# A change to a kernel

A Trainium2 kernel in Tile. Each change is traced through the code before it is run; then its result is given, and at the end why.

## The inputs

From the reference program:

~~~python
D_MODEL = 1024
BATCH = 1
SEQ = 512
DEPTH = 2
N_MIXERS = 4
RMS_EPS = 1e-6
LN_EPS = 1e-5
NEG_INF = -1e30
BIG = 1e9
D_FF = -(-8 * D_MODEL // (3 * 256)) * 256
CONV_WIDTH = 31
NSA_HEAD_DIM = 64
NSA_HEADS = D_MODEL // NSA_HEAD_DIM
NSA_KV_GROUPS = 4
NSA_CMP_BLOCK = 32
NSA_CMP_STRIDE = 16
NSA_SLC_BLOCK = 64
NSA_TOP_N = 16
NSA_LOCAL_BLOCKS = 2
NSA_WINDOW = 512
NSA_Q_CHUNK = 32
NSA_PROJ = NSA_HEADS * NSA_HEAD_DIM + 6 * NSA_KV_GROUPS * NSA_HEAD_DIM + 3 * NSA_HEADS
ROPE_THETA = 500000.0
ROPE_DIMS = NSA_HEAD_DIM // 4
S5_GROUP = 16
S5_STATE = 64
S5_N_GROUPS = D_MODEL // S5_GROUP
POOL_WINDOWS = (2, 4, 8, 16)
POOL_GROUP = D_MODEL // len(POOL_WINDOWS)
kernel_name = 'hybrid_conv_nsa_s5_pool_trunk'
~~~

The reference program's inputs, by name, type and shape:

~~~text
x: float32 [1, 512, 1024]
positions: int32 [512]
norm_mix: float32 [2, 1024]
norm_ffn: float32 [2, 1024]
ffn_w_in: float32 [2, 1024, 5632]
ffn_w_out: float32 [2, 2816, 1024]
conv_w_in: float32 [1, 1024, 2048]
conv_b_in: float32 [1, 2048]
conv_w_dw: float32 [1, 31, 1024]
conv_b_dw: float32 [1, 1024]
conv_ln_g: float32 [1, 1024]
conv_ln_b: float32 [1, 1024]
conv_w_out: float32 [1, 1024, 1024]
nsa_w_in: float32 [1, 1024, 2608]
nsa_q_gain: float32 [1, 64]
nsa_k_gain: float32 [1, 3, 64]
nsa_cmp_pos: float32 [1, 2, 32, 64]
nsa_cmp_w1: float32 [1, 2, 2048, 64]
nsa_cmp_b1: float32 [1, 2, 64]
nsa_cmp_w2: float32 [1, 2, 64, 64]
nsa_w_out: float32 [1, 1024, 1024]
s5_lam_re: float32 [0, 64, 64]
s5_lam_im: float32 [0, 64, 64]
s5_log_step: float32 [0, 64]
s5_b_re: float32 [0, 64, 64, 16]
s5_b_im: float32 [0, 64, 64, 16]
s5_c_re: float32 [0, 64, 16, 64]
s5_c_im: float32 [0, 64, 16, 64]
s5_d: float32 [0, 1024]
s5_w_glu: float32 [0, 1024, 2048]
s5_b_glu: float32 [0, 2048]
pool_w: float32 [0, 4, 256, 256]
pool_scale: float32 [0, 1024]
~~~

## The kernel

This version passes the check below. Parts that the changes do not touch are left out, as marked.

~~~python
import math
from contextlib import ExitStack
import numpy as np
import concourse.bass as bass
import concourse.tile as tile
from concourse import mybir
from concourse._compat import with_exitstack
F32 = mybir.dt.float32
F32R = mybir.dt.float32r
BF16 = mybir.dt.bfloat16
I32 = mybir.dt.int32
AF = mybir.ActivationFunctionType
ALU = mybir.AluOpType
AX = mybir.AxisListType
PSUM = bass.MemoryType.PSUM
P = 128
T = 512
D = 1024
NK = 8
FF = 2816
NF = 22
DH = 64
TAPS = 31
NCMP = 31
NEG = -1e30
RMS_EPS = 1e-6
LN_EPS = 1e-5
SCALE = DH ** -0.5
NGRP = 4
REP = 4
V_NM0, V_NF0, V_NM1, V_NF1 = 0, 8, 16, 24
V_BA, V_BG, V_BDW, V_LNG, V_LNB = 32, 40, 48, 56, 64
V_QG, V_QGP, V_KG, V_KGP = 72, 73, 74, 77
V_CB = 80
V_INVF, V_SGN, V_ISR, V_NISR = 82, 83, 84, 85
NVEC = 86
C_ID = 0
C_CADD = 128
C_CMUL = C_CADD + 256
NCST = C_CMUL + 128
N_MASK = 0
N_VM = 128
N_SEL = N_VM + 256
N_ST = N_SEL + 64
N_E = N_ST + 12
NNSA = N_E + 768
# ... lines 47 to 53 stand in the diff
TAB_K = 0
PRELOAD = True
SUM_V = (0, 3)
NSA_HOOKS = ("", "", "a", "b", "", "", "", "lc")
LOADQ = "sync"
FIN7 = 7
FINA = True
UF_BUFS = 3
BAND_BUFS = 3
BAND_V = (3,)
QV_ORDER = (0, 1, 2, 3, 4, 5, 6, 7, 8, 9)
MIDS = {4: ("k2",), 5: ("k3",), 6: ("k4",), 7: ("k5",)}
POSTS = {4: ("qy0", "m"), 5: ("o",), 7: ("n0",)}
VHOOKS = ((("qy1", "n1"), ("n2", "n3"), ("p", "p0", "p1")), (("p2",), (), ()))
LATE = ("p3",)
# ... lines 69 to 76 stand in the diff
PMB = 4
Q2B = 3
STB = 3
SCB = 1
WARMS = {3: 3, 6: 9, 7: 4, "t": 2, "m": 7, "r": 9}
EVAC_V = ((), (1, 3))
W_AT = (6, 12)
FFN_H = (5, 7)
STK_P = (0,)
OUT_N = 256
OHA = 4
OLAG = 0
SPLIT = {7: 2}
SHARE = {3: 8}
EH = 2
T1B = 1
QA_TAG = "qsq"
VW = (304, 256)
def _two_pi_pieces():
    rest, out = 2.0 * math.pi, []
    for _ in range(4):
        e = math.floor(math.log2(rest))
        q = 2.0 ** (e - 4)
        piece = math.floor(rest / q) * q
        out.append(piece)
        rest -= piece
    out.append(float(np.float32(rest)))
    return out
@with_exitstack
def trunk(ctx: ExitStack, tc: tile.TileContext, A, out):
    nc = tc.nc
    cst = ctx.enter_context(tc.tile_pool(name="cst", bufs=1))
    xp = ctx.enter_context(tc.tile_pool(name="xp", bufs=1))
    wp = ctx.enter_context(tc.tile_pool(name="wp", bufs=3))
# ... lines 111 to 114 left out
    def nm(s):
        cnt[0] += 1
        return f"{s}_{cnt[0]}"
    units = []
    def add(name, i, cols):
        units.append((A[name][i], cols))
# ... lines 121 to 155 left out
    def after(a, b):
        if b is not None:
            tc.add_manual_dep(a.ins, b.ins.name, mybir.DependencyInfo(
                mybir.DependencyClass.NoSync, mybir.DependencyReason.DATA), reason="order")
        return a
# ... lines 161 to 165 left out
        t = wp.tile([P, 1024], F32, tag="wr", name=f"wr{i}")
        nc.sync.dma_start(t[:, :cols], ap)
        raws[i] = t
    def w_hi(i):
# ... lines 170 to 173 left out
        hi = wp.tile([P, 1024], F32R, tag="wh", name=f"wh{i}", bufs=2)
        lo = wp.tile([P, 1024], F32R, tag="wl", name=f"wl{i}", bufs=2)
        after(nc.scalar.activation(hi[:, :cols], raws[i][:, :cols], AF.Copy), pin.get(AF))
        split[i] = (hi, lo)
    def w_lo(i=None):
        i = state["next"] if i is None else i
        if i in los or i >= len(units):
            return
        cols = units[i][1]
        hi, lo = split[i]
        after(nc.vector.tensor_tensor(lo[:, :cols], raws[i][:, :cols], hi[:, :cols], ALU.subtract), pin.get(ALU))
        los.add(i)
    def next_w(ahead=True):
        i = state["next"]
        w_hi(i)
        w_lo(i)
        state["next"] += 1
        if ahead:
            w_hi(i + 1)
        for k in range(i, i + 4):
            w_dma(k)
        return split[i]
    zb = cst.tile([P, T], BF16, name="zb")
    nc.vector.memset(zb, 0.0)
    if PRELOAD:
        dummy = cst.tile([P, 1], F32, name="dummy")
        nc.scalar.activation(dummy, zb[:, :1], AF.Copy)
    vec = cst.tile([P, NVEC], F32, name="vec")
    nc.sync.dma_start(vec, A["vec"])
    x = [xp.tile([P, T], F32, tag=f"x{m}", name=f"x{m}") for m in range(NK)]
    for m in range(NK):
        nc.sync.dma_start(x[m], A["xT"][m])
        if m in (0, 2, 4):
            w_dma(m // 2)
    npe = len(PE_CONV)
    cx0 = ExitStack()
# ... lines 210 to 219 stand in the diff
        return vec[:, col:col + n]
    ones1 = cst.tile([P, 1], F32, name="ones1")
    nc.gpsimd.memset(ones1, 1.0 / D)
    onesb = cst.tile([P, P], F32, name="onesb")
    nc.gpsimd.memset(onesb, 1.0 / D)
    halfpi = cst.tile([P, 1], F32, name="halfpi")
    nc.gpsimd.memset(halfpi, math.pi / 2)
    def mm3(ps, wh, wl, xh, xl, first, last):
        nc.tensor.matmul(ps, wh, xh, start=first, stop=False)
        nc.tensor.matmul(ps, wh, xl, start=False, stop=False)
        nc.tensor.matmul(ps, wl, xh, start=False, stop=last)
    def rsqrt(pool, a, rows, n, tag, eng=None):
        y = pool.tile([rows, n], F32, tag=tag + "y", name=nm("rsy"), bufs=1)
        t = pool.tile([rows, n], F32, tag=tag + "t", name=nm("rst"), bufs=1)
        nc.vector.tensor_scalar(t.bitcast(I32), a.bitcast(I32), 1, None, ALU.logical_shift_right)
        nc.vector.tensor_scalar(y.bitcast(I32), t.bitcast(I32), -1.0, float(0x5F3759DF), ALU.mult, ALU.add)
        for _ in range(3):
            if eng is nc.gpsimd:
                eng.tensor_tensor(t, y, y, ALU.mult)
                eng.tensor_tensor(t, t, a, ALU.mult)
                eng.tensor_scalar(t, t, -0.5, 1.5, ALU.mult, ALU.add)
                eng.tensor_tensor(y, y, t, ALU.mult)
                continue
            nc.vector.scalar_tensor_tensor(t, y, -0.5, y, ALU.mult, ALU.mult)
            nc.vector.tensor_tensor(t, t, a, ALU.mult)
            nc.vector.scalar_tensor_tensor(y, t, 1.5, y, ALU.add, ALU.mult)
        return y
    def warm(ps, n, behind=None):
        for _ in range(n):
            after(nc.tensor.matmul(ps, zb[:, :P], zb, start=True, stop=True), behind)
    hh, hl = [None] * NK, [None] * NK
    def split_x(m, gcol):
# ... lines 252 to 254 left out
        nc.scalar.activation(hh[m], x[m], AF.Copy, scale=g)
        nc.vector.scalar_tensor_tensor(hl[m], x[m], g, hh[m], ALU.mult, ALU.subtract)
    def sum_x(m, acc, eng=None, on_v=False):
# ... lines 258 to 260 left out
        else:
            nc.scalar.activation(sq, x[m], AF.Square)
# ... lines 263 to 272 left out
        ps = pool.tile([P, T], F32, tag=tag, name=nm("ssq"))
# ... lines 274 to 278 left out
    def norm_b(r, pool, tag):
        ps2 = pool.tile([P, T], F32, tag=tag, name=nm("rbc"))
        for t in range(4):
            nc.tensor.matmul(ps2[:, t * P:(t + 1) * P], r[:, t:t + 1].to_broadcast([P, P]), ident,
                             start=True, stop=True)
        R = tp.tile([P, T], F32, tag="Rb", name=nm("Rb"), bufs=1)
        nc.scalar.activation(R, ps2, AF.Copy)
        return R
    def proj_start(pool, tag, xh, xl, hooks=None, pre=None):
# ... lines 288 to 291 left out
        for i in range(4):
            wh, wl = next_w()
            for k2 in range(2):
                k = 2 * i + k2
                if pre and k + 1 < NK:
                    pre(k + 1)
                for m in range(4):
                    c = slice(k2 * T + m * P, k2 * T + (m + 1) * P)
                    mm3(pss[m], wh[:, c], wl[:, c], xh[k], xl[k], k == 0, k == NK - 1)
# ... lines 301 to 305 left out
    def proj_tile(pool, tag, xh=None, xl=None, mid=None):
        xh, xl = xh or hh, xl or hl
        ps = pool.tile([P, T], F32, tag=tag, name=nm("pp"))
        wh, wl = next_w()
        for k in range(NK):
            c = slice(k * P, (k + 1) * P)
            mm3(ps, wh[:, c], wl[:, c], xh[k], xl[k], k == 0, k == NK - 1)
# ... lines 313 to 317 left out
    def conv_module():
        acc = new_acc()
        with ExitStack() as cx:
            cp = cx.enter_context(tc.tile_pool(name="cp", bufs=1, side="right"))
            ct = cx.enter_context(tc.tile_pool(name="ct", bufs=2, side="right"))
            pa = cx.enter_context(tc.tile_pool(name="pa", bufs=1, space=PSUM))
            px = ExitStack()
            pm = px.enter_context(tc.tile_pool(name="pm", bufs=4, space=PSUM))
            pc = px.enter_context(tc.tile_pool(name="pc", bufs=2, space=PSUM))
            warm(pc.tile([P, T], F32, tag="pc", name="warm"), WARM0)
            u = [cp.tile([P, 32 + T], F32, tag=f"u{i}", name=f"u{i}") for i in range(NK)]
            for i in range(NK):
                nc.gpsimd.memset(u[i][:, :32], 0.0)
            vch = [t[:, 32:] for t in u]
            vt = [None] * NK
            band = {}
            def make_band(j, eng, late=False):
                t = cp.tile([P, 320, 16], F32, tag="bd", bufs=BAND_BUFS, name=f"bd{j}")
                b_ = eng.tensor_tensor(t, i16[:, None, :].to_broadcast([P, 320, 16]),
                                       wtab[:, j, :].unsqueeze(2).to_broadcast([P, 320, 16]), ALU.mult)
                if late:
                    tc.keep_in_program_order(b_)
                band[j] = t
            pend = [pm.tile([P, T], F32, tag="pm", name=nm("pp")) for _ in range(2)]
            for k in range(NK):
                split_x(k, V_NM0)
                if k % 2 == 0:
                    wh, wl = next_w()
                if k == TAB_K:
                    load_tables()
                for m in range(2):
                    c = slice(k % 2 * 256 + m * P, k % 2 * 256 + (m + 1) * P)
                    mm3(pend[m], wh[:, c], wl[:, c], hh[k], hl[k], k == 0, k == NK - 1)
                sum_x(k, acc, nc.gpsimd, k in SUM_V)
            for n in range(BAND_BUFS):
                if n in BAND_V:
                    with tc.high_priority(offset=BAND_OFF):
                        make_band(n, nc.vector)
                else:
                    make_band(n, nc.gpsimd, n == 0)
            R = norm_b(norm_a(acc, pa, "pa"), pa, "pa")
            last = {}
            def glu(i, pA, pG):
# ... lines 361 to 367 stand in the diff
                    ar, gr = (z.rearrange("p (t r) -> p t r", r=8) for z in (ar, gr))
                else:
                    dst = u[i][:, 32:]
                last["glu"] = nc.vector.scalar_tensor_tensor(dst, ar, v(V_BA + i), gr, ALU.add, ALU.mult)
            def wtap(i, j):
                return wdw[:, i * TAPS + j:i * TAPS + j + 1]
            def conv_dve(i):
                c = pc.tile([P, T], F32, tag="pc", name=f"cv{i}")
                nc.vector.tensor_scalar(c, u[i][:, 2:2 + T], wtap(i, 0), v(V_BDW + i), ALU.mult, ALU.add)
                for j in range(1, TAPS):
                    dst = vch[i] if j == TAPS - 1 else c
                    last["dve"] = nc.vector.scalar_tensor_tensor(dst, u[i][:, 2 + j:2 + j + T], wtap(i, j), c,
                                                                 ALU.mult, ALU.add)
                vt[i] = vch[i]
            def conv_share(i):
                c = sh["part", i] = pc.tile([P, T], F32, tag="pc", name=f"cs{i}")
                for j in range(TAPS - SHARE[i], TAPS):
                    first = j == TAPS - SHARE[i]
                    z = nc.vector.scalar_tensor_tensor(c, u[i][:, 2 + j:2 + j + T], wtap(i, j), sh["s"] if first else c,
                                                       ALU.mult, ALU.subtract if first else ALU.add)
                    if first:
                        after(z, last["dve"])
            def conv_pool(i):
                c = cp.tile([P, T], F32, tag=f"cq{i}", name=f"cq{i}")
                nc.gpsimd.tensor_scalar(c, u[i][:, 2:2 + T], wtap(i, 0), v(V_BDW + i), ALU.mult, ALU.add)
                for j in range(1, TAPS - SHARE.get(i, 0)):
                    t = ct.tile([P, T], F32, tag="ptap", bufs=3, name=nm("ptap"))
                    nc.scalar.activation(t, u[i][:, 2 + j:2 + j + T], AF.Copy, scale=wtap(i, j))
                    nc.gpsimd.tensor_tensor(c, c, t, ALU.add)
                vt[i] = c
            def views():
                z = tc.dram_tile([8, P, 64], F32, name=nm("swap"))
                return z.rearrange("r p t -> p r t"), z.rearrange("r (c g) t -> (r c) g t", g=8)
            def conv_pe_load(i):
                f = cp.tile([P, 8, 68], F32, tag="uf", bufs=UF_BUFS, name=f"uf{i}")
                nc.gpsimd.memset(f[:, :, :4], 0.0)
                chan, phase = views()
                nc.sync.dma_start(chan, u[i][:, 32:].rearrange("p (r t) -> p r t", r=8))
                nc.sync.dma_start(f[:, :, 4:], phase)
                return f
# ... lines 408 to 413 stand in the diff
                    for g in range(n):
                        for s in range(5):
                            for e in range(EH):
                                m = 8 // EH
                                b = (5 * (g0 + g) + s) * 8 + m * e
                                w = band[j][:, b:b + m, :].rearrange("p a b -> p (a b)")
                                last["conv"] = nc.tensor.matmul(
# ... lines 421 to 495 stand in the diff
                if i in PE_CONV:
                    ups[i] = conv_pe_load(i)
                else:
                    with tc.high_priority(offset=-100000):
                        (conv_dve if i in DVE_CONV else conv_pool)(i)
# ... lines 501 to 513 stand in the diff
            for i in range(1, NK):
                pA = proj_tile(pm, "pm")
                glu(i - 1, *pend)
                after_glu(i - 1)
                pG = proj_tile(pm, "pm")
                pend = (pA, pG)
                at(i)
            glu(NK - 1, *pend)
            after_glu(NK - 1)
            at(8)
            rs = ln_rows()
            px.close()
            po = cx.enter_context(tc.tile_pool(name="po", bufs=6, space=PSUM, reuse_waits="tile"))
            ah, al = [], []
            def ln_out(i):
                nc.vector.tensor_tensor(vch[i], vch[i], rs, ALU.mult)
                y = ct.tile([P, T], F32, tag="A", bufs=3, name=f"lny{i}")
                if i == 0:
                    box["a"] = [cp.tile([P, NK, T], F32R, tag="bd", bufs=BAND_BUFS, name=f"a{s}") for s in range(2)]
                h_, l_ = (z[:, i, :] for z in box["a"])
                for z in (h_, y):
                    nc.scalar.activation(z, vch[i], AF.Silu, scale=v(V_LNG + i), bias=v(V_LNB + i))
                nc.vector.tensor_tensor(l_, y, h_, ALU.subtract)
                ah.append(h_)
                al.append(l_)
            box = {}
            pss = proj_start(po, "po", ah, al, pre=ln_out)
            acc = new_acc()
            for m in range(NK):
                ps = pss[m] if m < 4 else proj_tile(po, "po", ah, al)
                nc.vector.tensor_tensor(x[m], x[m], ps, ALU.add)
                finish_x(m, V_NF0, acc, FINA and fin(m))
        return acc
    def ffn(acc, gnext):
        with ExitStack() as cx:
            fp = cx.enter_context(tc.tile_pool(name="fp", bufs=1, side="right", reuse_waits="tile"))
            ft = cx.enter_context(tc.tile_pool(name="ft", bufs=2, side="right", reuse_waits="tile"))
            pm = cx.enter_context(tc.tile_pool(name="fpm", bufs=6, space=PSUM, reuse_waits="tile"))
            pa = cx.enter_context(tc.tile_pool(name="fpa", bufs=2, space=PSUM, reuse_waits="tile"))
            box = {}
            def norm_1():
                box["r"] = norm_a(acc, pa, "pa")
            def norm_2():
                box["R"] = norm_b(box["r"], pa, "pa")
            pss = proj_start(pm, "pm", hh, hl, {FFN_H[0]: norm_1, FFN_H[1]: norm_2})
            R = box["R"]
            ah, al = [], []
            def act(f, pG, pU):
# ... lines 562 to 569 left out
                nc.scalar.activation(h_, y, AF.Copy)
                nc.vector.tensor_tensor(l_, y, h_, ALU.subtract)
# ... lines 572 to 575 left out
            for f in range(2, NF):
                pG = proj_tile(pm, "pm")
                pU = proj_tile(pm, "pm")
                act(f, pG, pU)
            acc = new_acc() if gnext is not None else None
            for m in range(NK):
                ps = pm.tile([P, T], F32, tag="pm", name=nm("fo"))
                for b, n in ((0, 8), (8, 8), (16, 6)):
                    wh, wl = next_w()
                    for k in range(n):
                        c = slice(k * P, (k + 1) * P)
# ... lines 587 to 591 left out
                else:
                    n = OUT_N if m == NK - 1 else T
# ... lines 594 to 597 left out
    def rope_tables():
# ... lines 599 to 601 left out
        nc.gpsimd.dma_start(pos, A["positions"].partition_broadcast(P))
# ... lines 603 to 616 left out
        nc.scalar.activation(cosT, n, AF.Sin, bias=halfpi, scale=-1.0)
# ... lines 618 to 620 left out
    def nsa(acc, cosT, sinT, gnext):
        cx = ExitStack()
        def pool(cxx, name, bufs, **kw):
            return cxx.enter_context(tc.tile_pool(name=name, bufs=bufs, **kw))
# ... lines 625 to 629 left out
        def consts(p):
            z = qk.tile([P, T], F32, tag="q2", name="cn", bufs=Q2B)
            nc.sync.dma_start(z[:, :256], A["cn"][:, N_VM:N_VM + 256])
            ez = [qk.tile([64, T], F32, tag=t, name=nm("cne"), bufs=b) for t, b in (("q2", Q2B), ("sc", 1))]
            for i in range(2):
                nc.sync.dma_start(ez[i][:, :384], A["cn"][:64, N_E + 384 * i:N_E + 384 * i + 384])
            sel = p.tile([P, 76], F32, name="sel")
            nc.sync.dma_start(sel, A["cn"][:, N_SEL:N_E])
            nc.sync.dma_start(mask[:, 384:], A["cn"][:, N_MASK:N_MASK + 128])
            er = p.tile([64, 6, P], F32R, name="er")
            def split_c():
                for i in range(2):
                    nc.scalar.activation(er[:, 3 * i:3 * i + 3], ez[i][:, :384].rearrange("p (a b) -> p a b", a=3), AF.Copy)
# ... lines 643 to 648 left out
        def qk_rs(C, ps, n, scale=1.0):
            p = C["p"]
            a = p.tile([P, T], F32, tag=QA_TAG, name=nm("qa"), bufs=SQB if QA_TAG == "qsq" else 1)
            nc.scalar.activation(a, ps, AF.Copy)
# ... lines 653 to 660 left out
            nc.vector.tensor_copy(y2[:, :, :, :n], y.rearrange("p (t n) -> p t n", t=4).unsqueeze(2)
                                  .to_broadcast([P, 4, 2, n]))
            py = p2.tile([P, T], F32, tag="p2", name=nm("qyt"))
            for t in range(4):
                nc.tensor.transpose(py[:64, t * P:(t + 1) * P], y2[:, t].rearrange("p a n -> p (a n)"), ident)
            ys = p.tile([64, T], F32R, tag="qys", name=nm("qys"), bufs=2)
            nc.scalar.activation(ys, py[:64], AF.Copy, scale=scale)
            nc.vector.scalar_tensor_tensor(ys[32:], py[32:64], scale, ys[32:], ALU.mult, ALU.subtract)
            return ys
        def qk_norm(C, q, c, y, dst, pp, tag):
            bc = pp.tile([P, T], F32, tag=tag, name=nm("bc"))
            after(nc.tensor.matmul(bc, C["er"][:, c, :], y, start=True, stop=True), pin.get("pe"))
# ... lines 673 to 686 left out
        def load_w1(c):
            t = ap_.tile([P, 2, 8, DH], F32, tag="w1v", name=f"w1_{c}", bufs=2)
            getattr(nc, LOADQ).dma_start(t, A["cw1"][c])
# ... lines 690 to 694 left out
        def loads():
            for c in (1, 0):
                load_w1(c)
                for par in range(2):
                    nc.gpsimd.dma_start(w2[par * 64:par * 64 + 64, c], A["cw2"][c])
# ... lines 700 to 705 left out
        def nsa_hooks():
            f = {"l": loads, "c": C["split"], "a": norm_1, "b": norm_2}
            hs = {}
            for i, z in enumerate(NSA_HOOKS):
# ... lines 710 to 716 left out
        def cmp_move(c):
            kb[c] = qk.tile([P, 8, 2, 66], F32, tag="S", name=f"kb{c}", bufs=STB)
            for par in range(2):
                nc.gpsimd.dma_start(kb[c][:, :, par, 64:], A["cpos"][:, c])
# ... lines 721 to 725 left out
        def post_1(q, gc):
            sq = kp.tile([P, T], F32, tag="qsq", name=nm("qsq"), bufs=SQB)
            nc.scalar.activation(sq, q, AF.Square)
            nc.scalar.activation(q, q, AF.Copy, scale=v(gc))
# ... lines 730 to 770 left out
        def k_move(c):
            k2s = []
            for par in range(2):
                hs = slice(par * 64, par * 64 + 64)
# ... lines 775 to 779 left out
        def k_stack(c):
# ... lines 781 to 783 left out
            for par in range(2):
                k2 = box["k2", c][par]
                hs = slice(par * 64, par * 64 + 64)
                tag = f"kst{c}" if par else f"ks{br}{a}"
                t = ap_.tile([P, T], F32R, tag=tag, name=nm("kst"))
                nc.scalar.activation(t, k2, AF.Copy)
                nc.vector.tensor_tensor(kl[hs], k2[hs], t[hs], ALU.subtract)
                kst[br, 2 * a + par] = t
        def cmp_mlp(c):
# ... lines 793 to 800 left out
            cb = kp.tile([P, 1], F32, name=f"cb{c}")
            nc.vector.tensor_tensor(cb, z[:, 64:65], v(V_CB + c), ALU.add)
            hv = hid[:, :, :31]
            nc.vector.tensor_scalar(hv, z[:, :64].rearrange("p (a n) -> p a n", a=2)[:, :, :31], cb, None, ALU.add)
# ... lines 805 to 808 left out
            nc.scalar.activation(t, t, AF.Tanh, scale=math.sqrt(2.0 / math.pi))
# ... lines 810 to 812 left out
        def cmp_out(c):
            hid = box["hid", c]
            for a in range(2):
                pks = [p2.tile([P, DH], F32, tag="p2", name=nm("pk")) for _ in range(1 + c)]
                if c == 0:
                    pk = pks[0]
                    for par in range(2):
                        hs = slice(par * 64, par * 64 + 64)
# ... lines 821 to 827 left out
                else:
                    h4 = kp.tile([P, 4, 32], F32, tag="h4", name=nm("h4"))
                    nc.vector.tensor_copy(h4, hid[:, a:a + 1, :].to_broadcast([P, 4, 32]))
                    for par in range(2):
                        hs = slice(par * 64, par * 64 + 64)
                        nc.tensor.matmul(pks[par], h4[hs].rearrange("p r n -> p (r n)"), w2[hs, 1, :],
                                         start=True, stop=True)
                    for jj in range(2):
# ... lines 836 to 839 left out
                        vch_ = ap_.tile([P, P], F32R, name=f"vch{a}{jj}")
                        vcl_ = ap_.tile([P, P], F32R, name=f"vcl{a}{jj}")
                        nc.scalar.activation(vch_, vm, AF.Copy)
                        nc.vector.tensor_tensor(vcl_, vm, vch_, ALU.subtract)
# ... lines 844 to 846 left out
        def q_pair(p):
            a = p // 2
            sc = qk.tile([P, 4, 2, 64], F32, tag="sc", name=nm("sc"), bufs=1)
            def move(jj):
                q = oT[2 * p + jj]
                box["q2", jj] = []
                for par in range(2):
                    hs = slice(par * 64, par * 64 + 64)
# ... lines 855 to 858 left out
            def stacks(jj):
                j = 2 * p + jj
                S2 = qk.tile([P, 1088], F32R, tag="S", name=nm("St"), bufs=STB)
                for par in range(2):
                    ls = slice(64 - par * 64, 128 - par * 64)
# ... lines 864 to 867 left out
                    else:
                        nc.scalar.activation(S, q2, AF.Copy)
                    nc.vector.tensor_tensor(S[ls], q2[ls], S[ls], ALU.subtract)
                    qst[j, par] = S
            def scores(jj):
# ... lines 873 to 876 left out
                nc.vector.scalar_tensor_tensor(
                    sc[:, :, jj, :], ps, -1.0,
                    cc[:, C_CADD:C_CADD + 256].rearrange("p (t n) -> p t n", t=4), ALU.mult, ALU.add)
            def soft_a():
                s3 = sc.rearrange("p t j (h n) -> p (t j h) n", h=2)
                m = qk.tile([P, 16], F32, tag="cm", name=nm("cm"), bufs=2)
                nc.vector.tensor_reduce(m, s3, AX.X, ALU.max)
                nc.vector.tensor_tensor(s3, s3, m.unsqueeze(2).to_broadcast([P, 16, 32]), ALU.subtract)
                sf = sc.rearrange("p t j n -> p (t j n)")
                nc.scalar.activation(sf, sf, AF.Exp)
            def soft_b():
                s3 = sc.rearrange("p t j (h n) -> p (t j h) n", h=2)
                s5 = sc.rearrange("p t j (h n) -> p t (j h) n", h=2)
                nc.vector.tensor_tensor(
                    s5, s5, cc[:, C_CMUL:C_CMUL + 128].rearrange("p (t n) -> p t n", t=4)
                    .unsqueeze(2).to_broadcast([P, 4, 4, 32]), ALU.mult)
                l = qk.tile([P, 16], F32, tag="cl", name=nm("cl"), bufs=2)
                nc.vector.tensor_reduce(l, s3, AX.X, ALU.add)
                nc.vector.tensor_scalar(l, l, 0.5, None, ALU.max)
                nc.vector.reciprocal(l, l)
                r0 = 2 * (p % 2)
                gv = gates[:, :, 8 * a:8 * a + 8].rearrange("p t (h r) -> p t r h", h=2)[:, :, r0:r0 + 2, :]
                lv = l.rearrange("p (t j h) -> p t j h", t=4, j=2)
                nc.vector.tensor_tensor(lv, lv, gv, ALU.mult)
                nc.vector.tensor_tensor(s3, s3, l.unsqueeze(2).to_broadcast([P, 16, 32]), ALU.mult)
            def trans():
                pt = pmt[0].tile([P, T], F32, tag=pmt[1], name=nm("pct"))
                for t in range(4):
                    nc.tensor.transpose(pt[:, t * P:(t + 1) * P], sc[:, t].rearrange("p j n -> p (j n)"), ident)
                ph = q3.tile([P, T], F32R, tag="pch", name=nm("pch"))
                pl = q3.tile([P, T], F32R, tag="pcl", name=nm("pcl"))
                nc.scalar.activation(ph, pt, AF.Copy)
                nc.vector.tensor_tensor(pl, pt, ph, ALU.subtract)
                pcT[p] = (ph, pl)
# ... lines 911 to 917 left out
        for c in range(2, 6):
# ... lines 919 to 927 left out
            elif c == 5:
                cmp_out(1)
        ps = proj_tile(px, "px")
# ... lines 931 to 933 left out
        ps = proj_tile(px, "px")
# ... lines 935 to 942 left out
        def v_mm(wn, pst, k0, n, w):
            wh, wl = wn
            for t in range(4):
                for k in range(k0, k0 + n):
                    c = slice((k - k0) * w, (k - k0 + 1) * w)
                    tk = slice(t * P, (t + 1) * P)
                    nc.tensor.matmul(pst[t], hh[k][:, tk], wh[:, c], start=k == 0, stop=False)
                    nc.tensor.matmul(pst[t], hh[k][:, tk], wl[:, c], start=False, stop=False)
                    nc.tensor.matmul(pst[t], hl[k][:, tk], wh[:, c], start=False, stop=k == NK - 1)
        def v_evac(hf, pst):
            br = 1 + hf
            z = vf[br] = ap_.tile([P, 4, 256], F32, tag="w1v", name=f"v{br}", bufs=2)
            for t in range(4):
                ps = pst[t]
# ... lines 957 to 959 left out
                else:
                    nc.scalar.activation(z[:, t], ps[:, :256], AF.Copy, scale=r1)
                if hf == 0:
                    nc.scalar.activation(gates[:, t], ps[:, 256:], AF.Copy, scale=nrt[:, t:t + 1])
# ... lines 964 to 985 left out
        def v_half(hf, *hooks):
            w = VW[hf]
            pst = [px.tile([P, w], F32, tag="px", name=nm("pv")) for _ in range(4)]
            for i, (k0, n) in enumerate(((0, 3), (3, 3), (6, 2))):
                wn = next_w(hf == 0 or i < 2)
                v_mm(wn, pst, k0, n, w)
                run(*hooks[i])
            v_evac(hf, pst)
        def sigm():
            g2 = gates.rearrange("p a b -> p (a b)")
            nc.vector.tensor_scalar(g2, g2, 80.0, None, ALU.min)
            nc.scalar.activation(g2, g2, AF.Exp)
            nc.vector.tensor_scalar(g2, g2, 1.0, None, ALU.add)
            nc.vector.reciprocal(g2, g2)
        last = 1
        for z in QV_ORDER[2:]:
            if z < 8:
                ps = proj_tile(px, "px", mid=lambda z=z: run(*MIDS.get(z, ())))
                if last is not None:
                    q_post(last)
                run(f"q{z}", *POSTS.get(z, ()))
                q_evac(z, ps)
                last = z
            else:
                if last is not None:
                    q_post(last)
                    last = None
# ... lines 1013 to 1021 left out
        pm = pool(ax, "apm", 1, space=PSUM, **rw)
# ... lines 1023 to 1027 left out
            U["P"] = q3.tile([P, 1280], F32, tag="Pm", name=nm("Pm"), bufs=PMB)
# ... lines 1029 to 1031 left out
        def scores(U, t):
# ... lines 1033 to 1037 left out
            lo = slice(par * 64, par * 64 + 64)
            w = P * (t + 1)
            n = max(w, 256)
            tq = slice(t * P, (t + 1) * P)
# ... lines 1042 to 1047 left out
            at_[AF] = nc.scalar.activation(Pt, Pt, AF.Exp, bias=mx, scale=-1.0, accum_out=sm)
# ... lines 1049 to 1059 left out
        def flip(U, kc):
            n = T - P * kc
            pt = p2.tile([P, T], F32, tag="p2", name=nm("T"))
            for t in range(kc, 4):
                o = offs(t) + P * kc
                nc.tensor.transpose(pt[:, (t - kc) * P:(t - kc + 1) * P], U["P"][:, o:o + P], ident)
# ... lines 1066 to 1068 left out
            else:
                nc.scalar.activation(U[kc], pt[:, :n], AF.Copy)
        ob, at_ = {}, {}
        def values(Us, kc):
            j, br = Us[0]["j"], Us[0]["br"]
            a = j // 4
            if br == 1 and kc == 3:
                ob["o"] = p2.tile([P, T], F32, tag="O", name=nm("O"), bufs=1)
                ph, pl = pcT[j // 2]
                ch, cl = vcb[a, j % 2]
                mm3(ob["o"], ch, cl, ph, pl, True, False)
            o = ob["o"]
            last = br == 2 and kc == 0
            for par in range(2):
                g = slice((2 * a + par) * DH, (2 * a + par + 1) * DH)
                nc.tensor.matmul(o[par * 64:par * 64 + 64, P * kc:], vf[br][:, kc, g], Us[par][kc], start=False,
                                 stop=last)
            if last:
                z = op.tile([P, T], F32, tag=f"o{j}", name=nm("o"))
                nc.scalar.activation(z, o, AF.Copy)
                oT[j] = z
        pmt[:] = pm, "pm"
# ... lines 1091 to 1129 left out
        def split_o(pl):
# ... lines 1131 to 1133 left out
            nc.scalar.activation(h_, oT[j], AF.Copy)
            nc.vector.tensor_tensor(l_, oT[j], h_, ALU.subtract)
# ... lines 1136 to 1164 left out
        with ExitStack() as sx:
# ... lines 1166 to 1168 left out
            while len(oh) < NK:
                split_o(ohp)
            for m in range(NK):
# ... lines 1172 to 1181 left out
        return tc.manual_schedule(engines={getattr(nc, e).engine for e in MAN[k]} if MAN[k] else None)
    with man("conv"):
        acc = conv_module()
    cx0.close()
    cosT, sinT = rope_tables()
    with man("ffn"):
        acc = ffn(acc, V_NM1)
    with man("nsa"):
        acc = nsa(acc, cosT, sinT, V_NF1)
    with man("ffn"):
        ffn(acc, None)
    hx[0].close()
def _constants():
    c = np.zeros((P, NCST), np.float32)
    z = np.zeros((P, NNSA), np.float32)
    p = np.arange(P)
    c[:, C_ID:C_ID + 128] = np.eye(P)
    z[:, N_MASK:N_MASK + 128] = np.where(p[None, :] > p[:, None], -NEG, 0.0)
    for i in range(2):
        for k in range(2):
            z[i * 64:(i + 1) * 64, N_SEL + k * 32 + 2 * k + i] = 1.0 / DH
        for k in range(6):
            z[32 * (k % 4) + 2 * (k // 4) + i, N_ST + 2 * k + i] = 1.0
            for b in (0, 32):
                z[b + 2 * k + i, N_E + k * 128 + i * 64:N_E + k * 128 + (i + 1) * 64] = 1.0
    n = np.arange(32)
    for t in range(4):
        tok = t * P + p
        ok = (16 * n[None, :] + 31 <= tok[:, None]) & (n[None, :] < NCMP)
        c[:, C_CADD + 64 * t:C_CADD + 64 * t + 64] = np.tile(np.where(ok, 0.0, NEG), (1, 2))
        c[:, C_CMUL + 32 * t:C_CMUL + 32 * t + 32] = ok
    for jj in range(2):
# ... lines 1214 to 1220 stand in the diff
    o["xT"] = f["x"][0].T.reshape(NK, P, T)
    o["positions"] = f["positions"]
    def cols(v):
        return v.reshape(-1, P).T
    vec = np.zeros((P, NVEC), np.float32)
    for base, v in ((V_NM0, f["norm_mix"][0]), (V_NF0, f["norm_ffn"][0]), (V_NM1, f["norm_mix"][1]),
                    (V_NF1, f["norm_ffn"][1]), (V_BA, f["conv_b_in"][0][:D]), (V_BG, f["conv_b_in"][0][D:]),
                    (V_BDW, f["conv_b_dw"][0]), (V_LNG, f["conv_ln_g"][0]), (V_LNB, f["conv_ln_b"][0])):
        vec[:, base:base + 8] = cols(v)
    swap = np.arange(DH)
    swap[:8], swap[8:16] = np.arange(8, 16), np.arange(8)
    def dup(v):
        return np.concatenate([v, v])
    qg, kg = f["nsa_q_gain"][0], f["nsa_k_gain"][0]
    vec[:, V_QG], vec[:, V_QGP] = dup(qg), dup(qg[swap])
    for b in range(3):
        vec[:, V_KG + b], vec[:, V_KGP + b] = dup(kg[b]), dup(kg[b][swap])
    for c in range(2):
        vec[:, V_CB + c] = dup(f["nsa_cmp_b1"][0, c])
    inv = np.float32(500000.0) ** (-np.arange(8, dtype=np.float32) / np.float32(8))
    d = np.arange(DH)
    vec[:, V_INVF] = dup(np.where(d < 16, inv[d % 8], 0.0))
    vec[:, V_SGN] = dup(np.where(d < 8, -1.0, np.where(d < 16, 1.0, 0.0)))
# ... lines 1244 to 1250 stand in the diff
    for n, i in enumerate(PE_CONV):
        w = wdw[:, i * P:(i + 1) * P].reshape(TAPS, 16, 8)
        for ph in range(8):
            for s in range(5):
                for r in range(8):
                    lag = 8 * s + r - ph
                    if 0 <= lag < TAPS:
                        wt[ph, :, n, :, s, r] = w[TAPS - 1 - lag]
    o["wtab"] = wt.reshape(P, len(PE_CONV), 320)
    def start_units(w):
        return w.reshape(4, 2, P, T).transpose(0, 2, 1, 3).reshape(4, P, 1024)
    def tiles(w):
        n = w.shape[1] // P
        return w.reshape(NK, P, n, P).transpose(2, 1, 0, 3).reshape(n, P, 1024)
    def pairs(w, half):
        n = half // P
        w = w.reshape(w.shape[0], 2, n, P).transpose(0, 2, 1, 3)
        return w.reshape(w.shape[0], 2 * half)
    cw = pairs(f["conv_w_in"][0], D)
    o["cw_s"] = cw[:, :256].reshape(4, 2, P, 256).transpose(0, 2, 1, 3).reshape(4, P, 512)
    o["cw_in"] = tiles(cw[:, 256:])
    co = f["conv_w_out"][0]
    o["cw_os"], o["cw_o"] = start_units(co[:, :T]), tiles(co[:, T:])
    fs, fi, o8, o6 = [], [], [], []
    for l in range(2):
        w = pairs(f["ffn_w_in"][l], FF)
        fs.append(start_units(w[:, :T]))
        fi.append(tiles(w[:, T:]))
        w = f["ffn_w_out"][l].reshape(NF, P, NK, P).transpose(2, 1, 0, 3)
        o8.append(w[:, :, :16].reshape(NK, P, 2, 1024).transpose(0, 2, 1, 3).reshape(16, P, 1024))
        o6.append(w[:, :, 16:].reshape(NK, P, 768))
    o["fw_s"], o["fw_in"] = np.concatenate(fs), np.concatenate(fi)
    o["fw_o8"], o["fw_o6"] = np.concatenate(o8), np.concatenate(o6)
    w = f["nsa_w_in"][0]
    kv = [[w[:, 1024 + b * 512 + c * 256:1024 + b * 512 + (c + 1) * 256] for c in range(2)] for b in range(3)]
    o["nw_s"] = start_units(np.concatenate([kv[0][0], kv[0][1]], 1))
    o["nw_k"] = tiles(np.concatenate([kv[1][0], kv[2][0]], 1))
    gt = w[:, 2560:]
    for hf in range(2):
        z = kv[1 + hf][1] if hf else np.concatenate([kv[1][1], gt], 1)
        z = z.reshape(NK, P, VW[hf]).transpose(1, 0, 2)
        o[f"nw_v{hf}a"] = np.stack([z[:, 0:3].reshape(P, -1), z[:, 3:6].reshape(P, -1)])
        o[f"nw_v{hf}b"] = z[:, 6:].reshape(1, P, -1)
    heads = [(2 * a + par) * 4 + r for a in range(2) for r in range(4) for par in range(2)]
    o["nw_q"] = tiles(np.concatenate([w[:, h * DH:(h + 1) * DH] for h in heads], 1))
    wo = f["nsa_w_out"][0]
    o["nw_o"] = np.concatenate([wo[h * DH:(h + 1) * DH] for h in heads], 0)
    o["nw_o"] = tiles(o["nw_o"])
    o["cw1"] = f["nsa_cmp_w1"][0].reshape(2, 2, 8, P, DH).transpose(0, 3, 1, 2, 4)
    o["cw2"] = f["nsa_cmp_w2"][0]
    o["cpos"] = f["nsa_cmp_pos"][0].reshape(2, 2, 8, P).transpose(3, 0, 2, 1)
    return {k: np.ascontiguousarray(x) for k, x in o.items()}
def kernel(**inputs):
# ... lines 1304 to 1307 left out
    aps = {k: nc.dram_tensor(k, a.shape, mybir.dt.from_np(a.dtype), kind="ExternalInput").ap()
           for k, a in arrays.items()}
    out = nc.dram_tensor("outT", (NK, P, T), F32, kind="ExternalOutput").ap()
# ... lines 1311 to 1313 left out
    got = np.asarray(r.results[0]["outT"])
    return np.ascontiguousarray(got.reshape(D, T).T).reshape(1, T, D)
~~~

## The check

Each version is built for the chip and then run in the instruction-level simulator with its race detector on. The run must end, and the outputs must be finite and agree with the reference within bounds. A version can fail by a data race, a semaphore race, a deadlock, NaN or inf, wrong values, a read of memory that it has not written, or a refusal by the build. The simulator fills memory that was never written with NaN and refuses most reads of bytes that still belong to an earlier tile. Tile gives a tile its slot at its first write; tiles of one tag take their slots in the order in which the code first writes them, while other ready work may be reordered; a deadlock over slots is found when the kernel is built.

## Change 1, to the kernel above

~~~diff
--- before.py
+++ after.py
@@ -47,7 +47,7 @@
 DVE_CONV = (0, 2)
 POOL_CONV = (1, 3)
 PE_CONV = (4, 5, 6, 7)
-LN_ORDER = (0, 1, 2, 4, 5, 3, 6, 7)
+LN_ORDER = (0, 1, 2, 3)
 WARM = 6
 WARM0 = 10
 MAN = {}
@@ -69,8 +69,13 @@
 LATE_AT = (0, 1, 2)
 TAIL = ((), (), ())
 BAND_OFF = -100000
-N8 = ("n0", "m0", "n1", "m1", "n2", "m2", "n3", "m3", "n4", "m4", "n5", "m5", "n6", "m6", "n7", "m7")
-CONV_AT = {6: ("c4",), 7: ("s",), 8: ("d3", "c5", "c6", "c7") + N8}
+N8 = ("w", "n0", "n1", "n2", "n3", "m0", "m1", "m2", "m3", "t", "g0", "g1", "g2", "g3")
+CONV_AT = {5: ("s",), 6: ("c4",), 8: ("d3", "c5", "c6", "c7") + N8}
+AR_B = 1
+NB_V = ()
+nln = len(LN_ORDER)
+PH_B = 48
+NPH = PH_B + 32
 LN_PER = 1
 FLIP_V = (1,)
 SQB = 5
@@ -210,10 +215,11 @@
     cb = cx0.enter_context(tc.tile_pool(name="cb", bufs=1, side="right"))
     wtab = cb.tile([P, npe, 320], F32, name="wtab")
     i16 = cb.tile([P, 16], F32, name="i16")
+    ph = cb.tile([P, NPH], F32, name="ph")
     wdw = cb.tile([P, NK * TAPS], F32, name="wdw")
     cc = cst.tile([P, NCST], F32, name="cc")
     def load_tables():
-        for t, n in ((i16, "i16"), (cc, "cc"), (wtab, "wtab"), (wdw, "wdw")):
+        for t, n in ((i16, "i16"), (cc, "cc"), (wtab, "wtab"), (wdw, "wdw"), (ph, "ph")):
             nc.sync.dma_start(t, A[n])
     ident = cc[:, C_ID:C_ID + 128]
     def v(col, n=1):
@@ -361,7 +367,7 @@
                 gr = ct.tile([P, T], F32, tag="A", bufs=3, name=f"gr{i}")
                 nc.vector.tensor_tensor(gr, pG, R, ALU.mult)
                 last["glu_act"] = nc.scalar.activation(gr, gr, AF.Sigmoid, bias=v(V_BG + i))
-                ar = ct.tile([P, T], F32, tag="B", bufs=2, name=f"ar{i}")
+                ar = ct.tile([P, T], F32, tag="B", bufs=AR_B, name=f"ar{i}")
                 nc.vector.tensor_tensor(ar, pA, R, ALU.mult)
                 if i in PE_CONV:
                     dst = u[i][:, 32:].rearrange("p (r t) -> p t r", r=8)
@@ -408,6 +414,11 @@
             def conv_pe(j, i, f):
                 ce = f[:, :, 4:]
                 chan, phase = views()
+                nb = cp.tile([P, 8, 64], F32, tag="c", bufs=2, name=f"nb{i}")
+                (nc.vector if i in NB_V else nc.gpsimd).tensor_tensor(
+                    nb, ph[:, PH_B + 8 * j:PH_B + 8 * j + 8].unsqueeze(2).to_broadcast([P, 8, 64]),
+                    sh["sp"][:, None, :].to_broadcast([P, 8, 64]), ALU.subtract)
+                q = ct.tile([P, 8, 64], F32, tag="A", bufs=3, name=f"cq{i}")
                 n = SPLIT.get(i, 8)
                 for g0 in range(0, 8, n):
                     ps = pm.tile([P, n, 64], F32, tag="pm", name=f"cpe{i}")
@@ -421,75 +432,97 @@
                                     ps[e * 64:e * 64 + 16 * m, g, :], w, f[:, g0 + g, 4 - s:68 - s],
                                     start=s == 0, stop=s == 4)
                     gs = slice(g0, g0 + n)
-                    nc.scalar.activation(ce[:, gs], ps, AF.Copy)
+                    nc.vector.tensor_tensor(ce[:, gs], ps, nb[:, gs], ALU.add)
                     nc.sync.dma_start(phase[:, gs], ce[:, gs])
+                    nc.scalar.activation(q[:, gs], ce[:, gs], AF.Square)
                 if j + BAND_BUFS < npe:
                     make_band(j + BAND_BUFS, nc.vector if j + BAND_BUFS in BAND_V else nc.gpsimd)
-                c = cp.tile([P, 8, 64], F32, tag="c", bufs=2, name=f"c{i}")
-                nc.sync.dma_start(c, chan)
-                vt[i] = c
+                vt[i] = u[i][:, 32:].rearrange("p (r t) -> p r t", r=8)
+                nc.sync.dma_start(vt[i], chan)
+                sh["g", i] = ce, q, n
             sh = {}
-            def ln_shift(chs):
+            def by_phase(z):
+                return z.rearrange("p (t r) -> p r t", r=8)
+            def ln_shift(i):
                 ps = pa.tile([P, T], F32, tag="pa", name="shift")
-                for n, i in enumerate(chs):
-                    nc.tensor.matmul(ps, onesb, vt[i], start=n == 0, stop=n == len(chs) - 1)
+                nc.tensor.matmul(ps, onesb, vt[i], start=True, stop=True)
                 s = ct.tile([P, T], F32, tag="s", name="s", bufs=1)
-                nc.scalar.activation(s, ps, AF.Copy, scale=float(D / (128 * len(chs))))
-                sh["s"] = s
-            def ln_stat(i, n):
-                s = sh["s"]
-                if i in PE_CONV:
-                    z = nc.vector.scalar_tensor_tensor(
-                        vch[i].rearrange("p (t r) -> p t r", r=8), vt[i].rearrange("p r t -> p t r"), v(V_BDW + i),
-                        s.rearrange("p (t r) -> p t r", r=8), ALU.add, ALU.subtract)
-                elif i in SHARE:
+                nc.scalar.activation(s, ps, AF.Copy, scale=float(D / 128))
+                s2 = ct.tile([16, 8, 64], F32, tag="ptap", name="s2", bufs=3)
+                nc.scalar.activation(s2, by_phase(ps[:16]), AF.Copy, scale=float(D / 128))
+                z = tc.dram_tile([8, 16, 64], F32, name=nm("swap"))
+                nc.sync.dma_start(z.rearrange("r c t -> c r t"), s2)
+                sp = cp.tile([P, 64], F32, name="sp")
+                nc.sync.dma_start(sp, z.rearrange("r c t -> (r c) t"))
+                sh["s"], sh["sp"] = s, sp
+            def ln_stat(i):
+                if i in SHARE:
                     z = nc.vector.tensor_tensor(vch[i], vt[i], sh["part", i], ALU.add)
                 else:
-                    z = nc.vector.tensor_tensor(vch[i], vt[i], s, ALU.subtract)
+                    z = nc.vector.tensor_tensor(vch[i], vt[i], sh["s"], ALU.subtract)
                 after(z, last["glu"])
                 q = ct.tile([P, T], F32, tag="A", name=f"lsq{i}", bufs=3)
                 z = nc.scalar.activation(q, vch[i], AF.Square)
                 after(z, last["glu_act"])
                 return q
-            def ln_sum(i, n, q):
+            def ln_sum(n, q):
                 if n == 0:
                     sh["ps"] = pa.tile([P, T], F32, tag="pst", name="lnst", bufs=1)
-                for e, z in enumerate((vch[i], q)):
+                for e, z in enumerate((vch[LN_ORDER[n]], q)):
                     r0 = 64 * (n % 2) + 32 * e
-                    z = nc.tensor.matmul(sh["ps"][r0:r0 + 32], onesb[:, :32], z, start=n < 2, stop=n >= NK - 2)
-                    last["sum", n, e] = after(z, last["conv"])
-                if n == 0:
-                    sh["w"] = pc.tile([P, T], F32, tag="pc", name="warm")
-                if n in WARMS:
-                    warm(sh["w"], WARMS[n], last["sum", n, 1])
+                    z = nc.tensor.matmul(sh["ps"][r0:r0 + 32], onesb[:, :32], z, start=n < 2, stop=n >= nln - 2)
+                    last["pe"] = after(z, last["conv"])
+            def ph_sum(j):
+                if j == 0:
+                    sh["G"] = pm.tile([P, 8, 64], F32, tag="pm", name="lng")
+                ce, q, n = sh["g", PE_CONV[j]]
+                for g0 in range(0, 8, n):
+                    gs = slice(g0, g0 + n)
+                    for e, z in enumerate((ce, q)):
+                        r0 = 64 * (j % 2) + 32 * e
+                        z = nc.tensor.matmul(sh["G"][r0:r0 + 32, gs], ph[:, :32], z[:, gs], start=j < 2,
+                                             stop=j >= npe - 2 and g0 + n == 8)
+                        last["pe"] = after(z, last["conv"])
+            def ln_tok():
+                rows = ct.tile([P, 8, 64], F32, tag="ptap", name="rows", bufs=3)
+                nc.scalar.activation(rows, by_phase(sh["ps"]), AF.Copy)
+                ps = pm.tile([P, 4, 2, 2, 32], F32, tag="pm", name="lnrt")
+                for b in range(4):
+                    w = nc.tensor.transpose(ps[:, b].rearrange("p a b c -> p (a b c)"),
+                                            rows[:, 2 * b:2 * b + 2].rearrange("p a t -> p (a t)"), ident)
+                last["pe"] = w
+                st = sh["st"] = ct.tile([P, 2, 4], F32, name="st4", bufs=1)
+                nc.vector.tensor_reduce(st, ps[:, :, :, :, 0].rearrange("p t h e -> p e t h"), AX.X, ALU.add)
             def ln_rows():
-                rows = ct.tile([P, T], F32, tag="ptap", name="rows", bufs=3)
-                nc.scalar.activation(rows, sh["ps"], AF.Copy)
-                ps = pm.tile([P, 4, 2, 2, 32], F32, tag="pm", name="lnrt")
-                for t in range(4):
-                    w = nc.tensor.transpose(ps[:, t].rearrange("p a b c -> p (a b c)"), rows[:, t * P:(t + 1) * P],
-                                            ident)
+                red = ct.tile([P, 64], F32, name="red", bufs=1)
+                nc.vector.tensor_reduce(red, sh["G"].rearrange("p g t -> p t g"), AX.X, ALU.add)
+                ps = pa.tile([P, 8], F32, tag="pst", name="lnpt", bufs=1)
+                for o in range(2):
+                    w = nc.tensor.matmul(ps[64 * o:64 * o + 64], red, ph[:, 32 + 8 * o:40 + 8 * o], start=True, stop=True)
                 warm(sh["w"], WARMS["t"], w)
-                st = ct.tile([P, 2, 4], F32, name="st4", bufs=1)
-                nc.vector.tensor_reduce(st, ps[:, :, :, :, 0].rearrange("p t h e -> p e t h"), AX.X, ALU.add)
+                st = sh["st"]
+                nc.vector.tensor_tensor(st, st, ps.rearrange("p (e b) -> p e b", e=2), ALU.add)
                 mean, msq = st[:, 0], st[:, 1]
                 var = ct.tile([P, 4], F32, name="var4", bufs=1)
                 nc.vector.scalar_tensor_tensor(var, mean, -1.0, mean, ALU.mult, ALU.mult)
                 nc.vector.tensor_tensor(var, var, msq, ALU.add)
                 nc.vector.tensor_scalar(var, var, 0.0, LN_EPS, ALU.max, ALU.add)
                 rs = rsqrt(ct, var, P, 4, "lnr")
-                out = []
                 for z in (mean, rs):
                     pb = (pm if z is mean else pa).tile([P, T], F32, tag="pm" if z is mean else "pa", name=nm("lnb"))
-                    for t in range(4):
-                        w = nc.tensor.matmul(pb[:, t * P:(t + 1) * P], z[:, t:t + 1].to_broadcast([P, P]), ident,
-                                             start=True, stop=True)
+                    for b in range(4):
+                        w = nc.tensor.matmul(by_phase(pb)[:, 2 * b:2 * b + 2], z[:, b:b + 1].to_broadcast([P, P]),
+                                             ident.rearrange("p (a t) -> p a t", a=2), start=True, stop=True)
                     warm(sh["w"], WARMS["m" if z is mean else "r"], w)
                     if z is mean:
                         mb = ct.tile([P, T], F32, tag="s", name="mb", bufs=1)
                         nc.scalar.activation(mb, pb, AF.Copy)
                         for i in range(NK):
-                            nc.gpsimd.tensor_tensor(vch[i], vch[i], mb, ALU.subtract)
+                            if i in PE_CONV:
+                                vch[i] = cp.tile([P, T], F32, tag="c", bufs=2, name=f"c{i}")
+                                nc.gpsimd.tensor_tensor(by_phase(vch[i]), vt[i], by_phase(mb), ALU.subtract)
+                            else:
+                                nc.gpsimd.tensor_tensor(vch[i], vch[i], mb, ALU.subtract)
                 return pb
             ups = {}
             def after_glu(i):
@@ -501,13 +534,21 @@
             def at(i):
                 for z in CONV_AT.get(i, ()):
                     if z == "s":
-                        ln_shift(LN_ORDER[:1])
+                        ln_shift(LN_ORDER[0])
+                    elif z == "t":
+                        ln_tok()
+                    elif z == "w":
+                        sh["w"] = pc.tile([P, T], F32, tag="pc", name="warm")
+                    elif z[0] == "w":
+                        warm(sh["w"], int(z[1:]), last["pe"])
                     elif z[0] == "d":
                         conv_share(int(z[1:]))
                     elif z[0] == "n":
-                        sh[z] = ln_stat(LN_ORDER[int(z[1:])], int(z[1:]))
+                        sh[z] = ln_stat(LN_ORDER[int(z[1:])])
                     elif z[0] == "m":
-                        ln_sum(LN_ORDER[int(z[1:])], int(z[1:]), sh["n" + z[1:]])
+                        ln_sum(int(z[1:]), sh["n" + z[1:]])
+                    elif z[0] == "g":
+                        ph_sum(int(z[1:]))
                     else:
                         c = int(z[1:])
                         conv_pe(PE_CONV.index(c), c, ups[c])
@@ -1214,7 +1255,13 @@
         for par in range(2):
             r0 = jj * 64 + par * 32
             z[r0:r0 + 32, N_VM + jj * 128 + par * 64:N_VM + jj * 128 + par * 64 + 64] = 1.0
-    return c, z, np.tile(np.eye(16, dtype=np.float32), (8, 1))
+    ph = np.zeros((P, NPH), np.float32)
+    ph[p, p // 16] = 1.0 / D
+    for h in range(2):
+        for e in range(2):
+            for r in range(8):
+                ph[64 * h + 32 * e + r, 32 + 8 * (r % 2) + 4 * e + r // 2] = 1.0
+    return c, z, np.tile(np.eye(16, dtype=np.float32), (8, 1)), ph
 def _layout(a):
     f = {k: np.asarray(a[k]) for k in a}
     o = {}
@@ -1244,7 +1291,10 @@
     vec[:, V_ISR] = dup((d < 16) * 1.0)
     vec[:, V_NISR] = dup((d >= 16) * 1.0)
     o["vec"] = vec
-    o["cc"], o["cn"], o["i16"] = _constants()
+    o["cc"], o["cn"], o["i16"], o["ph"] = _constants()
+    bdw = f["conv_b_dw"][0].reshape(NK, 16, 8)
+    for n, i in enumerate(PE_CONV):
+        o["ph"][:, PH_B + 8 * n:PH_B + 8 * n + 8] = np.tile(bdw[i], (8, 1))
     wdw = f["conv_w_dw"][0]
     o["wdw"] = wdw.reshape(TAPS, NK, P).transpose(2, 1, 0).reshape(P, NK * TAPS)
     wt = np.zeros((8, 16, len(PE_CONV), 8, 5, 8), np.float32)
~~~

### Trace

1. The hunks in order.
   - LN_ORDER shrinks to (0, 1, 2, 3).
   - N8 and CONV_AT become a new hook sequence. "s" runs at 5, c4 at 6, and d3, c5, c6, c7, w, n0-n3, m0-m3, t, g0-g3 at 8. AR_B, NB_V, nln, PH_B and NPH are added.
   - A `ph` [P, 80] SBUF constant and its load are added.
   - Tag B drops to one buffer.
   - conv_pe adds `nb` (tag "c", 2 bufs) and `q` (tag "A", 3 bufs), evacuates with a Vector add, and moves channel data back into `u[i]`. It stores `sh["g", i] = ce, q, n`.
   - ln_shift adds `s2`, a DRAM swap and `sp`.
   - ln_stat and ln_sum cover four tiles only. ph_sum adds PSUM tile `lng` (tag pm), ln_tok adds `lnrt` (tag pm), and ln_rows adds `red` and `lnpt` (tag pst). The mean subtraction creates tiles c4..c7 (tag "c").
   - The hook dispatcher gains t, w and g.
   - `_constants` and `_layout` fill `ph`.

2. The constant `ph`. Columns 0..7 hold 1/D at p // 16 and columns 8..31 stay zero. Columns 32..47 hold the selector and 48..79 the bias, so NPH = 80 fits. The phase view is `(r c) g t`, so partition 16r + c holds channel 8c + g. The bias `bdw[i]` of shape (16, 8), tiled 8 times, puts b[8c + g] at partition 16r + c, which matches. It is loaded in load_tables before conv_pe reads it.

3. Does the shift arrive in phase layout? `onesb` gives all 128 output rows the same sum, so ps[:16] is 16 equal rows. `s2` is [16, 8, 64] with token 8t + r at [r, t]. The DRAM tile is [8, 16, 64], and read as (r c) t it gives `sp`[16r + c, t]. GpSimd reads only `ph` and `sp` in SBUF, so no PSUM operand reaches it. Hook "s" runs at 5, before c4 at 6, and vt[0] was set in after_glu(0). The layout is right.

4. Selector columns. G row 64h + 32e + r goes to column 32 + 8(r % 2) + 4e + r // 2. For r = 5, e = 1 this is 32 + 8 + 4 + 2 = 46, in slice 40:48 of o = 1, local column 6 = e 1, b 2. The transposes in ln_tok put phases 2b and 2b + 1 on partitions 64(r % 2) + t of block b, so phase 5 is o = 1, b = 2. The two agree, and `st` [P, 2, 4] adds correctly.

5. Accumulation flags. In lnst, n = 0 and 1 start and n = 2 and 3 stop, in rows 64(n % 2) + 32e, one quadrant each. In `lng`, j = 0 and 1 start with n = 8 over the whole bank row. j = 3 has SPLIT 2 and adds four column slices with start False. By the Trainium skill's PSUM page a matmul without the first flag adds where the bit is set, and last_mm has no observable effect. The sums hold.

6. PSUM space and tags. pa has tags pa and pst, pm has 4 banks and pc has 2, so 8 banks. lnpt takes pst after `rows` has read lnst. `sh["w"]` takes a pc slot after cv2. Nothing extra is needed here.

7. Tag "c" with 2 slots. The order of first writes is nb4, nb5, nb6, nb7, c4, c5, c6, c7. c6 needs c4 released, and c4's last readers are in ln_out(4). ln_out(4) needs rs and c4, not c6. This closes without a cycle.

8. Tag "uf". `f = cp.tile([P, 8, 68], F32, tag="uf", bufs=UF_BUFS, ...)` has UF_BUFS = 3, which the diff does not alter, and PE_CONV has four members. uf4, uf5 and uf6 take the three slots, and uf7's first write is `nc.gpsimd.memset(f[:, :, :4], 0.0)` in after_glu(7). It needs uf4's slot. Who reads uf4 last? Before the change it was conv_pe(4): the matmuls, the evacuation and the phase DMA, all at hook 6. Now `ce = f[:, :, 4:]` is kept in `sh["g", 4]` and read by ph_sum(0), hook g0, at 8. So uf4's release depends on g0.

9. Can g0 run without uf7? ph_sum ends each matmul with `last["pe"] = after(z, last["conv"])`. When g0 is traced, `last["conv"]` was last set in c7, because c5, c6 and c7 stand earlier in CONV_AT[8]. That is the final conv matmul of i = 7, whose moving operand is `f[:, g0 + g, 4 - s:68 - s]` of uf7. The chain is: g0 on uf4 after conv matmul 7, after uf7's memset and load, after uf4's release, after g0. It is a closed cycle. A NoSync edge still orders the scheduler, so g0 cannot be placed first.

10. Is some other path releasing uf4 early? The release of a tile depends on all its accessors, and ph_sum's matmul over `z[:, gs]` with z = ce is one. Nothing copies ce elsewhere. `q` holds only squares. The suspicion stands.

11. Tag "A" with 3 slots. First writes late in the phase: cq4, gr6, gr7, cq5, cq6, cq7, lsq0..lsq3. gr tiles free in glu, but cq4, cq5 and cq6 stay live until g0, g1 and g2. cq7 therefore waits for g0. g0 is the first write of `lng`, tag pm, which comes after `lnrt` in that tag. lnrt needs `rows`, then lnst, then m0..m3, which need lsq0..lsq3, and those are written after cq7 in tag A. This is a second cycle, independent of the first.

12. Remaining places. The DMA into `u[i]` follows the chan store's read of it and all are tracked accesses. AR_B = 1 only delays `ar` until the previous glu's read. SBUF growth is 320 B for `ph`, 256 B for `sp` and 256 B for `red`, against 2 KiB saved by tag B, so space is not the issue.

13. Weighing. The arithmetic and layouts hold. Two slot cycles are certain on every schedule: four kept `uf` tiles in three slots, closed by `last["conv"]`, and four kept squares in three "A" slots, closed by the tag order of pm. No order of ready work escapes either, and the build looks for slot cycles before any value is computed. The forecast is a deadlock found while the kernel is being built.

Verdict before the run: it deadlocks (chance of passing: 4 in 100).

### Result

The version deadlocked.

~~~text
DeadlockException: Deadlock detected!
Tile uf7_1149 (needed by I-1150, InstMemset from kernel.py::409) is waiting for a slot of tag 'uf' of pool 'cp' (bufs=3); all of that tag's slots are held by uf4_858, uf5_943, uf6_1107.
Tile wh20_1609 (needed by I-1611, InstActivation from kernel.py::181) is waiting for a slot of tag 'wh' of pool 'wp' (bufs=2); all of that tag's slots are held by wh18_1113, wh19_1569.
Tile wr23_1652 (needed by I-1653, InstDMACopy from kernel.py::172) is waiting for a slot of tag 'wr' of pool 'wp' (bufs=3); all of that tag's slots are held by wr20_1116, wr21_1572, wr22_1612.
If the tiles on a line above must be live at the same time, raise bufs= for their tag or give some of them another tag.
  line 1361, in kernel: with tile.TileContext(nc, schedule_with_timeline_sim=True) as tc:
~~~

## Trying a fix

Steps 9 and 11 found it: uf7 waits while uf4, uf5 and uf6 fill the 3 slots of 'uf', and tag A closes likewise. Phase sums must release both kept tiles before c7's matmuls and lnrt; interleaving the hooks does this without more SBUF.

~~~diff
--- before.py
+++ after.py
@@ -70,6 +70,6 @@
 TAIL = ((), (), ())
 BAND_OFF = -100000
-N8 = ("w", "n0", "n1", "n2", "n3", "m0", "m1", "m2", "m3", "t", "g0", "g1", "g2", "g3")
-CONV_AT = {5: ("s",), 6: ("c4",), 8: ("d3", "c5", "c6", "c7") + N8}
+N8 = ("w", "n0", "n1", "n2", "n3", "m0", "m1", "m2", "m3", "t")
+CONV_AT = {5: ("s",), 6: ("c4",), 8: ("d3", "c5", "g0", "c6", "g1", "c7", "g2", "g3") + N8}
 AR_B = 1
 NB_V = ()
~~~

g0 now follows conv 5, so uf4 and cq4 are released without uf7 or cq7. Then cq7 is written, and g1 to g3 free slots for the lsq tiles. Tile lng takes one of four pm slots earlier, leaving three for cpe6, cpe7 and lnrt, which is enough. No SBUF is added. A hidden fault in the unrun layout or space total remains possible, but the recount favours a pass. Chance of passing: 82 in 100.

The patched version passed the check.

The run confirms that the reordered hooks build and give right values in the simulator; the patched version was not run on a chip. The patch cures the fault and keeps the change. It gives up the late batch: g0 is tied to conv 5, and `lng` holds a `pm` slot from before cpe6. "Phase sums must release both kept tiles" is too strong: more slots are another route, untested here for space.

## Why change 1 failed

A slot returns only after every accessor of its tile, whatever view the accessor uses. The message names the tiles that wait and the tiles that hold the slots; that a release depends on all accessors of the tile is Tile's rule, and the late reader is read from the code. Here `ce = f[:, :, 4:]`, kept in `sh["g", i]`, is still the `uf` tile. Before the change conv_pe itself held the last reader, so three slots served four tiles whatever the later hooks waited for.

On a chip. The build stops while the instructions are being ordered, so no program exists and nothing reaches a chip.

The trace in hindsight. The forecast was right, and steps 8 and 9 decided it. Step 10 is wrong that nothing copies `ce` elsewhere: `nc.sync.dma_start(phase[:, gs], ce[:, gs])` copies it to DRAM, from where it goes on into `u[i]`. `ph_sum` still reads `ce` itself, so the release of uf4 waits for g0 all the same.

Step 11's second cycle also holds in the code, but the message does not name tag "A", so no run shows that cycle by itself. The patched version has neither: g0 stands before c6 and c7, so it is traced while `last["conv"]` belongs to tile 5, and `lng` now precedes `lnrt` in tag pm.

The pass also settles the layout and accumulation questions of steps 2 to 5 in the simulator, since those lines are unchanged. The bank count in step 6 is also the count before the change, since the diff adds no PSUM tag and no PSUM slot.

To carry over. When a change adds a later reader to a rotating tile, count the tiles of that tag written before that reader against `bufs`. Then evaluate any mutable order handle such as `last["conv"]` at the point where the reader is traced. A count above `bufs` is not yet a fault: in the patched version uf7's memset still stands before g0 in the code. It deadlocks when the reader that would free the slot itself waits, directly or through other work, for the tile that needs that slot, and all other slots of that tag stay held too.
